# A change to a kernel

A Trainium2 kernel in Tile. Each change is traced through the code before it is run; then its result is given, and at the end why.

## The inputs

From the reference program:

~~~python
D_MODEL = 1024
BATCH = 1
SEQ = 256
DEPTH = 1
CONV_CH = 512
CONV_WIDTH = 31
N_HEADS = 8
N_KV_HEADS = 2
HEAD_DIM = 64
WINDOW = 128
ATTN_BLOCK = 128
N_GROUPS = 4
EXPERTS_PER_GROUP = 8
N_EXPERTS = N_GROUPS * EXPERTS_PER_GROUP
EXPERT_TOP_K = 2
D_FF_EXPERT = 512
MOE_BLOCK = 128
NORM_EPS = 1e-6
Q_DIM = N_HEADS * HEAD_DIM
KV_DIM = N_KV_HEADS * HEAD_DIM
IN_COLS = 2 * CONV_CH + Q_DIM + 2 * KV_DIM + 2 * D_MODEL
GRID_W = 64
CTX_LEN = 256
EPS = 1e-6
AXIS_ROPE_DIM = HEAD_DIM // 2
ROPE_THETA = 10000.0
Q_BLOCK = 128
HY_DIM = D_MODEL // 2
HY_ORDER = 2
HY_SHORT = 3
HY_EMB_BANDS = 16
HY_EMB_DIM = 1 + 2 * HY_EMB_BANDS
HY_FFN = 64
HY_FAST_DECAY = 0.3
HY_SLOW_DECAY = 1.5
HY_TARGET = 1e-2
Q_DIM_2 = N_HEADS * HEAD_DIM
KV_DIM_2 = N_KV_HEADS * HEAD_DIM
HY_COLS = (HY_ORDER + 1) * HY_DIM
GATE_COLS = 2 * D_MODEL
IN_COLS_2 = Q_DIM_2 + 2 * KV_DIM_2 + HY_COLS + GATE_COLS
PEER_HEADS = 8
PEER_N_KEYS = 128
PEER_N_EXPERTS = PEER_N_KEYS * PEER_N_KEYS
PEER_DK = 256
def setup_inputs(seed=0):
    out = dict(first_inputs(seed))
    for name, value in second_inputs(seed + 1).items():
        if name != "x":
            out[name + "_2"] = value
    return out
def setup_inputs(seed=0):
    import zlib
    import numpy as np
    out = dict(_drawn_inputs(seed))
    spreads = {}
    factors = {'g_mix': 2.696,
     'ln_conv_b': 3.033,
     'sinks': 3.08,
     'b_group': 4.952,
     'b_expert': 3.096,
     'norm_mix_g_2': 5.067,
     'norm_ffn_g_2': 23.96,
     'q_norm_g_2': 23.706,
     'k_norm_g_2': 27.862,
     'hy_conv_b_2': 4.854,
     'hf_b1_2': 5.451,
     'hf_b2_2': 5.047,
     'hf_b3_2': 3.728,
     'hf_freq_2': 8.0,
     'final_norm_g_2': 7.849,
     'b_dw': 3.029,
     'ln_conv_g': 4.182}
    for name, (base, spread) in spreads.items():
        noise = np.random.default_rng([zlib.crc32(name.encode()), seed]).standard_normal(out[name].shape)
        drawn = base * np.exp(spread * noise) if base else spread * noise
        out[name] = __import__('jax').numpy.asarray(drawn.astype(out[name].dtype))
    for name, factor in factors.items():
        out[name] = (out[name] * factor).astype(out[name].dtype)
    return out
~~~

## The kernel

This version passes the check below. Parts that the changes do not touch are left out, as marked.

~~~python
import math
from contextlib import ExitStack
import numpy as np
import concourse.bass as bass
import concourse.tile as tile
from concourse import mybir
F32 = mybir.dt.float32
F32R = mybir.dt.float32r
BF = mybir.dt.bfloat16
I32 = mybir.dt.int32
U32 = mybir.dt.uint32
AF = mybir.ActivationFunctionType
# ... lines 13 to 16 left out
D = 1024
S = 256
# ... lines 19 to 22 left out
    o = 0
    for name, n in (("g_mix", 8), ("b_dw", 4), ("w_dw", 124), ("ln_g", 4), ("ln_b", 4),
                    ("g_ffn", 8), ("norm_mix", 8), ("norm_ffn", 8), ("hcw", 36), ("hcb", 12),
                    ("ada_b", 48), ("hfb", 4), ("cc", 16), ("gfin", 8)):
        _CV[name] = (o, n)
        o += n
    return o
NCV = _cv_layout()
_RV = {"sinks": (0, 8), "rb": (8, 36), "qg": (44, 64), "kg": (108, 64)}
NRV = 172
class K:
    NF = 2
    HQ = (0, 2, 3, 3)
    FA = (3, 5, 7)
    F4 = (1, 4, 7, 10, 13)
    def __init__(self, tc, A, out, dbg=None):
        self.tc, self.nc, self.A, self.out, self.dbg = tc, tc.nc, A, out, dbg or {}
        self.n = 0
    def T(self, pool, shape, dt=F32, tag=None, bufs=None):
        self.n += 1
        nm = f"{tag or 't'}_{self.n}"
        kw = {"bufs": bufs} if bufs else {}
        return pool.tile(list(shape), dt, name=nm, tag=tag or nm, **kw)
# ... lines 46 to 51 stand in the diff
        if p is None:
            v = tag[:, :math.prod(shape)]
            if len(shape) == 2:
                v = v.rearrange("p (a b) -> p a b", a=shape[0])
            (eng or self.nc.sync).dma_start(v, src)
            return v
        if self.wrap and self.wi == len(pools):
            self.wpools, self.wrap, self.wi = self.wrap, None, 0
        t = self.T(p, [128, 1024], F32, tag)
        n = 1
        for s in shape:
            n *= s
        v = t[:, :n]
        if len(shape) == 2:
            v = v.rearrange("p (a b) -> p a b", a=shape[0])
        (eng or self.nc.sync).dma_start(v, src)
        return v
    def wsplit(self, w, o=None):
        shp = list(w.shape)
        if o:
            hi, lo = o
        else:
            hi = self.T(self.hp, shp, F32R, "hi")
            lo = self.T(self.hp, shp, F32R, "lo")
        ins = self.nc.scalar.activation(hi, w, AF.Copy)
        self.last_split = self.nc.vector.tensor_tensor(lo, w, hi.bitcast(F32), op=OP.subtract)
        if self.holds:
            h = self.holds.pop(0)
# ... lines 80 to 82 left out
        return hi, lo
# ... lines 84 to 94 left out
    def split(self, pool, src, tag, bufs=None):
        shp = list(src.shape)
        hi = self.T(pool, shp, F32R, tag + "h", bufs)
        lo = self.T(pool, shp, F32R, tag + "l", bufs)
        self.nc.scalar.activation(hi, src, AF.Copy)
        self.nc.vector.tensor_tensor(lo, src, hi.bitcast(F32), op=OP.subtract)
        return hi, lo
    def mm3(self, ps, ah, al, bh, bl, first, last):
        mm = self.nc.tensor.matmul
        ins = mm(ps, ah, bh, start=first, stop=False)
# ... lines 105 to 131 left out
            nc.vector.scalar_tensor_tensor(scr, x, 1.0, x, op0=OP.mult, op1=OP.mult, accum_out=ss)
        else:
            self.last_sq = nc.scalar.activation(scr, x, AF.Square, accum_out=ss)
        if c == 0:
            nc.vector.tensor_scalar(e, ss, 1.0 / D, EPS, op0=OP.mult, op1=OP.add)
        else:
            nc.vector.tensor_scalar(v, ss, 1.0 / D, e, op0=OP.mult, op1=OP.add)
            nc.gpsimd.tensor_tensor(y, v, self.mhalf[:, 0:1], op=OP.pow)
        return self.rq[4]
    def cv(self, name, i=0, n=1):
        o, w = _CV[name]
        return self.cvt[:, o + i:o + i + n]
    def build(self):
        tc, nc, A = self.tc, self.nc, self.A
        with ExitStack() as es:
            keep = es.enter_context(tc.tile_pool(name="keep", bufs=1))
            self.keep = keep
            self.wA = es.enter_context(tc.tile_pool(name="wA", bufs=4))
            self.hp = es.enter_context(tc.tile_pool(name="hp", bufs=3))
            self.pp = es.enter_context(tc.tile_pool(name="pp", bufs=8, space=PSUM))
            self.dp = es.enter_context(tc.tile_pool(name="dp", bufs=1, space=DRAM))
            er = es.enter_context(ExitStack())
# ... lines 154 to 160 stand in the diff
                self.l1 = l1 = pool(e1, "l1")
                self.l2 = pool(e1, "l2")
                ew = ExitStack()
                wB = pool(ew, "wB", 7)
                self.wpools = [(self.wA, "wA")] * 4 + [(wB, "wB")] * 7
                self.h = self.T(l1, [128, 2, D], F32, "h")
                for t in range(2):
                    nc.sync.dma_start(self.h[:, t, :], A["x"][t * 128:(t + 1) * 128, :])
                self.cvt = self.T(l1, [128, NCV], F32, "cv")
                nc.sync.dma_start(self.cvt, A["cvec"])
                self.ident = self.T(keep, [128, 128], F32, "ident")
                nc.scalar.dma_start(self.ident, A["ident"])
                self.mhalf = self.T(keep, [128, 32], F32, "mhalf")
                nc.vector.memset(self.mhalf, -0.5)
                nc.scalar.activation(self.T(keep, [128, 1], F32, "warm"), self.mhalf[:, 0:1], AF.Tanh)
                self.iota = self.T(keep, [128, 128], F32, "iota")
                nc.scalar.dma_start(self.iota, A["iota"].to_broadcast([128, 128]))
                self.rev4 = self.T(keep, [128, 4], F32, "rev4")
                nc.vector.tensor_scalar(self.rev4, self.iota[:, 0:4], -1.0, 4.0, op0=OP.mult, op1=OP.add)
                tri = self.T(l1, [128, 128], F32, "tri")
                nc.scalar.dma_start(tri, A["tri"])
                self.trib, self.oneb = self.T(l1, [128, 128], BF, "trib"), self.T(l1, [128, 128], BF, "oneb")
                self.tri = tri
                self.rv = self.T(l1, [128, NRV], F32, "rv")
                nc.scalar.dma_start(self.rv, A["rvec"].to_broadcast([128, NRV]))
                with ExitStack() as e2:
                    self.m1 = pool(e2, "m1")
                    self.adag = self.ada()
                    self.mix1()
                    self.ada_late()
                with ExitStack() as e2:
                    self.me = pool(e2, "me")
                    self.wE = ExitStack()
                    wC = pool(e2, "wC", 3)
                    self.early = [(self.l2, n) for n in ("kv", "kfc", "kfa0", "kfb0", "kfa1", "kfb1")]
# ... lines 196 to 203 stand in the diff
                    self.m2o = pool(e2, "m2o")
                    self.m2e = ExitStack()
                    self.wpools = [(self.wA, "wA")] * 4 + [(pool(self.m2e, "wD", 3), "wD")] * 3
                    self.m2 = pool(self.m2e, "m2")
                    self.mix2()
                    self.peer_in()
            with ExitStack() as e1:
                self.pb = pool(e1, "pb")
                self.rt = pool(e1, "rt")
                self.gp = pool(e1, "gp", 3)
                self.peer()
    def xT(self, pool, x3, rstd, sc, bi, tag, xr=None, f=None, both=False, x32=None, early=(0,), behind=None):
        nc = self.nc
        fpool = f or pool
        xr = x3 if xr is x3 else self.T(xr or pool, [128, 2, D], F32, "xxr")
        for t in range(2):
            iv = nc.vector.tensor_scalar(xr[:, t, :], x3[:, t, :], rstd[:, t:t + 1], None, op0=OP.mult)
            if behind:
                self.after(iv, behind)
        ia = self.last_sq
        if both:
            hl = self.T(pool, [128, 8, 2, S], F32R, tag)
            hi, lo = hl[:, :, 0], hl[:, :, 1]
        else:
            hi = self.T(pool, [128, 8, S], F32R, tag + "h")
            lo = self.T(pool, [128, 8, S], F32R, tag + "l")
        pv = [self.ps().rearrange("p (a t) -> p a t", a=2) for _ in range(4)]
# ... lines 231 to 237 left out
        holds = [(ia, iv) if e else None for e in early]
        pairs = []
        for k in range(8):
            a, p = k % 2, pv[k % 4][:, k // 4, :]
            if bi:
                if a == 0:
                    f = self.T(fpool, [128, 2, S], F32, "xf", 2)
                i0, ia = ia, nc.scalar.activation(hi[:, k, :], p, AF.Identity, scale=sc(k), bias=bi(k))
# ... lines 246 to 252 left out
                if a:
                    iv = nc.vector.tensor_tensor(lo[:, k - 1:k + 1, :], f, hi[:, k - 1:k + 1, :].bitcast(F32),
                                                 op=OP.subtract)
            else:
                ia = nc.scalar.activation(hi[:, k, :], p, AF.Copy, scale=sc(k))
                iv = nc.vector.scalar_tensor_tensor(lo[:, k, :], p, sc(k), hi[:, k, :].bitcast(F32),
# ... lines 259 to 261 left out
        self.holds = holds + [pairs[q] for q in self.HQ]
# ... lines 263 to 266 left out
        return hl if both else (hi, lo)
    def col_group(self, srcs, xh, xl):
        w = [self.wsplit(self.wload(src, [8, 128])) for src in srcs]
        p = [self.ps()[:, :S] for _ in srcs]
# ... lines 271 to 297 left out
    def ada_late(self):
        for b in self.late:
            self.ada_part(*b)
        self.late = []
    def ada(self):
        nc, A, keep, l1 = self.nc, self.A, self.keep, self.l1
        cst = self.T(l1, [128, 8, 32], F32, "cst")
        nc.vector.memset(cst, 0.0)
        cc = self.cv("cc", 0, 16)
        th = self.T(l1, [128, 16], F32, "cth")
        nc.scalar.activation(th, cc, AF.Tanh, scale=0.5)
        nc.vector.scalar_tensor_tensor(th, th, 1.0, cc, op0=OP.add, op1=OP.mult)
        for i in range(2):
            nc.vector.tensor_scalar(cst[:, :, i], th[:, 8 * i:8 * i + 8], 0.5, None, op0=OP.mult)
        self.modT = self.T(keep, [128, 48, 2], F32, "modT")
        for b in range(4):
            w = []
            for u in range(4):
                w.append(self.wload(A["ada"][4 * b + u].rearrange("p (k c) -> p k c", k=2), [2, 512]))
                if u == 1:
                    p = self.ps()
                if u % 2:
                    for k in range(2 * u - 2, 2 * u + 2):
                        g = k % 4
                        ins = nc.tensor.matmul(p[32 * g:32 * g + 32, :], cst[:, k, :], w[k // 2][:, k % 2, :],
                                               start=k < 4, stop=k >= 4)
                        if b > 1:
                            self.after(ins, self.routed)
                if u == 1 and b < 2:
# ... lines 327 to 333 stand in the diff
    def ada_part(self, b, sx):
        nc = self.nc
        q = self.ps()
        for a in range(4):
            ins = nc.tensor.transpose(q[:, a * 128:(a + 1) * 128], sx[:, a * 128:(a + 1) * 128], self.ident)
            if b > 1:
                self.after(ins, self.gathered_pe)
        for i in range(2):
            nc.vector.tensor_reduce(
                self.modT[:, 4 * b:4 * b + 4, i],
                q.rearrange("p (a g r) -> p a g r", a=4, g=4)[:, :, :, i], axis=AX.X, op=OP.add)
    def ada_end(self):
        self.ada_late()
        self.ma = self.T(self.keep, [128, 3, 8], F32, "ma")
        self.ada_vec(0, 16, 2, ((8, 0, "norm_mix"), (8, 1, "norm_mix")), 0)
        self.nc.vector.tensor_tensor(self.ma[:, 0, :], self.ma[:, 0, :], self.cv("gfin", 0, 8), op=OP.mult)
    def ada_vec(self, lo, hi, n, parts=(), i0=0):
        nc, m = self.nc, self.modT
        nc.vector.tensor_tensor(m[:, lo:hi, 0:n], m[:, lo:hi, 0:n],
                                self.cv("ada_b", lo, hi - lo)[:, :, None].to_broadcast([128, hi - lo, n]), op=OP.add)
        for i, (o, c, nm) in enumerate(parts):
            nc.vector.scalar_tensor_tensor(self.ma[:, i0 + i, :], m[:, o:o + 8, c], 1.0, self.cv(nm, 0, 8),
                                           op0=OP.add, op1=OP.mult)
    def ada_row(self):
# ... lines 358 to 360 left out
        th = self.T(self.hp, [128, D], F32, "lo")
# ... lines 362 to 383 left out
    def mix1(self):
        nc, m1, A = self.nc, self.m1, self.A
        ws = A["ws1"]
        wi = [0]
        def nxt():
            wi[0] += 1
            return ws[wi[0] - 1]
        self.ada_on, self.ada_n, self.ada_to, self.late = False, 0, 8, []
        for c, t in ((0, 0), (1, 0), (0, 1), (1, 1)):
            rstd = self.rms_part(m1, self.h, t, c, "r1", c == 1)
        x32 = self.T(m1, [128, 8, S], F32, "x32")
        xh, xl = self.xT(m1, self.h, rstd, lambda k: self.cv("g_mix", k), None, "x", x32=x32, early=(1,))
        nc.gpsimd.tensor_copy(self.trib, self.tri)
        nc.gpsimd.memset(self.oneb, 1.0)
        vt = self.T(m1, [128, 4, 30 + S], F32, "vt")
        nc.vector.memset(vt[:, :, 0:30], 0.0)
        acc = self.T(m1, [128, 4, S], F32, "acc")
        b2 = self.T(m1, [128, 4], F32, "b2")
# ... lines 402 to 418 left out
        def pace():
            for _ in range(6):
# ... lines 421 to 423 left out
        for i in range(4):
            if i == 1:
                self.pace = pace
            pa = self.col_tile(nxt().rearrange("p (k c) -> p k c", k=8), xh, xl)
            pg = self.col_tile(nxt().rearrange("p (k c) -> p k c", k=8), xh, xl)
            th = self.T(m1, [128, S], F32, "th", 2)
# ... lines 430 to 432 left out
        qT = self.T(m1, [128, 4, S], F32, "qT")
        for j in range(4):
            p = self.col_tile(nxt().rearrange("p (k c) -> p k c", k=8), xh, xl)
            nc.scalar.activation(qT[:, j, :], p, AF.Copy)
        kT = self.T(m1, [128, S], F32, "kT")
        p = self.col_tile(nxt().rearrange("p (k c) -> p k c", k=8), xh, xl)
        nc.scalar.activation(kT, p, AF.Copy)
        v = self.T(m1, [128, 2, 128], F32, "v")
        w = self.wload(nxt().rearrange("p (k c) -> p k c", k=8), [8, 128])
# ... lines 442 to 450 left out
        th = self.T(m1, [128, 16, S], F32, "thg")
        for j in range(16):
            src = nxt().rearrange("p (k c) -> p k c", k=8)
# ... lines 454 to 457 left out
        for g in (cg, self.ag):
            for _ in g:
# ... lines 460 to 462 left out
        mh = self.T(m1, [128, 8, S], F32R, "xh")
        ml = self.T(m1, [128, 8, S], F32R, "xl")
        for jj in range(4):
            for _ in range(2):
                self.ada_step()
            wa = self.wsplit(self.wload(nxt(), [1024]))
# ... lines 469 to 472 left out
        for _ in lg:
            pass
        for jj in range(4):
            wc = self.wsplit(self.wload(nxt(), [1024]))
            self.ada_step()
            for a in range(2):
                j = 2 * jj + a
                self.merge_b(j, wc, a, convh, convl, th[:, j, :], th[:, 8 + j, :], mh, ml, m1)
# ... lines 481 to 484 left out
        def more():
            x = self.T(m1, [128, 2, 2, 512], F32R, "x32")
            return x[:, 0], x[:, 1]
        self.tokmajor_out(nxt, mh, ml, fin, more)
# ... lines 489 to 506 left out
    def tokmajor_out(self, nxt, mh, ml, fin, more):
        def part(w, kk, t, p):
            wh, wl = w
            s = slice(t * 128, (t + 1) * 128)
            for a in range(2):
                k = 2 * kk + a
                self.mm3(p[t], mh[:, k, s], ml[:, k, s], wh[:, a, :], wl[:, a, :], k == 0, k == 7)
        for c in range(2):
            p = [self.ps(), self.ps()]
            ws = []
            for kk in range(4):
                ws.append(self.wsplit(self.wload(nxt().rearrange("p (k c) -> p k c", k=2), [2, 512]),
                                      more() if kk == 3 else None))
                if kk < 2:
                    for t in range(2):
                        part(ws[kk], kk, t, p)
            for t in range(2):
                for kk in (2, 3):
                    part(ws[kk], kk, t, p)
                fin(t, c, p[t])
    def conv_ln(self, acc):
        nc, m1 = self.nc, self.m1
        chl = self.T(m1, [128, 2, 4, S], F32R, "pT")
        ch, cl = chl[:, 0], chl[:, 1]
        yield ch, cl
        ones = self.T(m1, [128, 128], F32, "ones")
# ... lines 533 to 536 left out
        mu = self.T(m1, [128, S], F32, "mu")
# ... lines 538 to 540 left out
        sq = self.T(m1, [128, 4, S], F32, "xxr")
# ... lines 542 to 549 left out
        rs = self.rsqrt(m1, pv, 0.25 / 512, [128, 2])
        dg = self.T(m1, [128, 2, 128], F32, "dg")
# ... lines 552 to 559 left out
        hb = self.T(m1, [128, 8], F32, "hb")
        nc.vector.tensor_scalar(hb[:, 0:4], self.cv("ln_g", 0, 4), 0.5, None, op0=OP.mult)
        nc.vector.tensor_scalar(hb[:, 4:8], self.cv("ln_b", 0, 4), 0.5, None, op0=OP.mult)
        for i in range(4):
            th = self.T(m1, [128, S], F32, "th", 2)
            z = self.T(m1, [128, S], F32, "z", 3)
# ... lines 566 to 571 left out
    def attn1(self, qT, kT, v):
        nc, m1, A = self.nc, self.m1, self.A
        bias = self.T(m1, [128, 8, S], F32, "alibi")
        nc.scalar.dma_start(bias, A["alibi"])
        oh = self.T(m1, [128, 4, S], F32R, "oh")
        ol = self.T(m1, [128, 4, S], F32R, "ol")
        yield oh, ol
        for n in range(2):
# ... lines 580 to 582 left out
            sc = self.T(m1, [128, 8, S], F32, "xxr")
            for jj in range(2):
                pp = [self.ps().rearrange("p (a k) -> p a k", a=2) for _ in range(2)]
# ... lines 586 to 596 left out
            mx = self.T(m1, [128, 8], F32, "mx", 2)
# ... lines 598 to 600 left out
            nm = self.T(m1, [128, 8], F32, "nm", 2)
            nc.vector.tensor_scalar(nm, mx, -1.0, None, op0=OP.mult)
            ds = self.T(m1, [128, 8], F32, "ds", 2)
            nc.vector.tensor_tensor(ds, sk, mx, op=OP.subtract)
            se = self.T(m1, [128, 8], F32, "se", 2)
            nc.scalar.activation(se, ds, AF.Exp)
            sm = self.T(m1, [128, 8], F32, "sm", 2)
# ... lines 608 to 614 left out
            r = self.T(m1, [128, 8], F32, "rc", 2)
# ... lines 616 to 623 left out
            pT = self.T(m1, [128, 2, 8, 128], F32, "pT")
# ... lines 625 to 643 left out
    def moe(self, wC):
        nc, me, A = self.nc, self.me, self.A
# ... lines 646 to 648 left out
        xT = self.T(me, [128, 8, S], F32, "XT", 2)
        pl = [self.ps(), self.ps()]
        pv = [self.ps().rearrange("p (a t) -> p a t", a=2) for _ in range(4)]
# ... lines 652 to 662 left out
        L = self.T(me, [128, 2, 36], F32, "L")
# ... lines 664 to 668 left out
        xh = self.T(me, [128, 2, D], F32R, "xnh")
        xl = self.T(me, [128, 2, D], F32R, "xnl")
# ... lines 671 to 675 left out
        def v(shape, dt=F32):
            return self.T(me, [128] + shape, dt)
        self.ada_on, self.ada_to = True, 16
        for _ in range(8):
# ... lines 680 to 713 left out
        R = v([2, 32])
# ... lines 715 to 717 left out
        def weights():
            if not weighted:
                weighted.append(1)
                first = nc.vector.tensor_copy(cnt, pr[:, 64:96])
                self.after(first, self.last_sel)
                nc.scalar.activation(ge, gd, AF.Exp)
                self.after(nc.vector.tensor_reduce(gs, ge, axis=AX.X, op=OP.add), first)
                nc.vector.reciprocal(pg, gs)
                w2, w1 = v([2, 2]), v([2])
                self.after(tt(w1, tv[:, :, 1], tv[:, :, 0], op=OP.subtract), first)
                nc.scalar.activation(w1, w1, AF.Exp)
                ts(gs, w1, 1.0, None, op0=OP.add)
                nc.vector.reciprocal(gs, gs)
                tt(w2[:, :, 0], gs, pg, op=OP.mult)
                tt(w2[:, :, 1], w2[:, :, 0], w1, op=OP.mult)
                tt(W, M, w2[:, :, 0:1].to_broadcast([128, 2, 32]), op=OP.mult)
                tt(M2, M2, w2[:, :, 1:2].to_broadcast([128, 2, 32]), op=OP.mult)
                tt(W, W, M2, op=OP.add)
                nc.vector.tensor_reduce(cmax, cnt, axis=AX.X, op=OP.max)
                nc.vector.tensor_copy(cmi, cmax)
            return W
        def low():
            prev = self.last_sel
            while parts:
                lk, hk, r, xk = parts.pop(0)
                ins = stt(lk, hk, r, xk, op0=OP.mult, op1=OP.subtract)
                self.after(ins, prev)
                prev = self.last_sel = ins
        self.R, self.W, self.cnt, self.cmi, self.xnh, self.xnl = R, W, cnt, cmi, xh, xl
        wg = A["w_gate"].rearrange("e (p k) f -> e p k f", p=128)
        wu = A["w_up"].rearrange("e (p k) f -> e p k f", p=128)
# ... lines 749 to 766 stand in the diff
                if e < hi:
                    back(e)
                    mid = self.expert_mid(st)
                    if pend:
                        self.combine(*pend)
                        pend = None
                    if e % 2 == 0:
                        sws.append(self.selw(cur[1], e % 4))
                    if e % 4 == 2 and e + 2 < 32:
                        nxt = group(e + 2)
                    back(e, True)
                if e > lo and e % 2 == 0:
# ... lines 779 to 790 stand in the diff
            if self.wrap or bg and steps * 2 >= (e + 1 - e0) * 3 or again and fresh:
                return
            if not bg:
                e0 = e
                self.open_bp()
                bg = self.background()
            fresh = next(bg, True)
            steps += 1
        first = self.gather(R[:, :, 0:4], lambda: weights()[:, :, 0:4], low=low)
        self.ada_end()
        r = self.wi % len(self.wpools)
        pools = self.wpools[r:] + self.wpools[:r] + wC
# ... lines 803 to 829 stand in the diff
                stt(x, cnt, lim, x, op0=OP.is_gt, op1=OP.add)
            nc.vector.tensor_copy(c0, x)
            for sh in (1, 2, 4, 8, 16):
                nc.vector.tensor_copy(c1[:, :sh], c0[:, :sh])
                tt(c1[:, sh:], c0[:, sh:], c0[:, :32 - sh], op=OP.add)
                c0, c1 = c1, c0
            tt(ex, c0, x, op=OP.subtract)
            for j in range(7):
                ts(oh, c0, float(j), None, op0=OP.is_gt)
                stt(oh, ex, float(j), oh, op0=OP.is_le, op1=OP.mult)
                s8 = ov[:, 7 + j, 0:8]
                tt(pr, oh, iota[:, 0:32], op=OP.mult)
                nc.vector.tensor_reduce(s8[:, 0:1], pr, axis=AX.X, op=OP.add)
                ts(bk, ex, -64.0, 64.0 * (j + 1), op0=OP.mult, op1=OP.add)
                tt(bk, bk, oh, op=OP.mult)
                nc.vector.tensor_reduce(s8[:, 1:2], bk, axis=AX.X, op=OP.add)
                nc.vector.tensor_reduce(s8[:, 2:3], oh, axis=AX.X, op=OP.add)
                ts(s8[:, 2:3], s8[:, 2:3], 1000.0, -1000.0, op0=OP.mult, op1=OP.add)
                tt(s8[:, 2:3], s8[:, 2:3], s8[:, 1:2], op=OP.subtract)
                rj, wj = [ov[:, 7 + j, 8 + 2 * i:10 + 2 * i][:, :, None] for i in range(2)]
                for t in range(2):
                    tt(pr, oh, self.R[:, t, :], op=OP.mult)
                    nc.vector.tensor_reduce(rj[:, t, :], pr, axis=AX.X, op=OP.add)
                    tt(pr, oh, self.W[:, t, :], op=OP.mult)
                    nc.vector.tensor_reduce(wj[:, t, :], pr, axis=AX.X, op=OP.add)
                ts(rj, rj, s8[:, 2:3], None, op0=OP.add)
                ei = ov[:, 7 + j, 16:17].bitcast(I32)
                nc.vector.tensor_copy(ei, s8[:, 0:1])
                e = nc.values_load(ei[0:1, 0:1], engines=[mybir.EngineType.SP], min_val=0, max_val=31)
                t = self.T(self.hp, [128, D], F32, "lo")
                XT, sw = self.gather(rj, lambda: wj, [self.T(self.hp, [128, 128], F32R, "lo"), t[:, 0:128], t[:, 512:D]])
                def part(w, a, n):
                    return w[bass.ds(e, 1), :, a:a + n, :].rearrange("a p k f -> p (a k) f")
# ... lines 863 to 869 stand in the diff
        tt = nc.vector.tensor_tensor
        n = R4.shape[2]
        sh = [128, 2, n, 64]
        if own:
            sg, sw = [x.rearrange("p (t e s) -> p t e s", t=2, e=n) for x in own[:2]]
            XT = own[2].rearrange("p (k s) -> p k s", k=8)
        else:
            sg = self.T(me, [128, 2, 4, 64], F32R, "selg", 2)[:, :, 0:n, :]
            sw = self.T(me, [128, 2, 4, 64], F32, "selw", 2)[:, :, 0:n, :]
            XT = self.T(me, [128, 8, 256], F32, "XT", 2)[:, :, 0:64 * n]
        self.last_sel = tt(sg, self.iota[:, None, None, 1:65].to_broadcast(sh), R4[:, :, :, None].to_broadcast(sh), op=OP.is_equal)
        if low:
            low()
        W4 = W4()
        tt(sw, sg.bitcast(F32), W4[:, :, :, None].to_broadcast(sh), op=OP.mult)
        pk = []
        def part(k, t, x, first, last):
            r = sg[:, t].rearrange("p e s -> p (e s)")
            self.gathered_pe = nc.tensor.matmul(pk[k // 2][:, k % 2, :], x[:, t, k * 128:(k + 1) * 128], r,
                                                start=first, stop=last)
        def out(k):
            self.last_act = nc.scalar.activation(XT[:, k, :], pk[k // 2][:, k % 2, :], AF.Copy, scale=self.cv("g_ffn", k))
        def bank():
            pk.append(self.ps().rearrange("p (a s) -> p a s", a=2)[:, :, 0:64 * n])
        if low:
            prev = None
            for t, x in ((0, self.xnh), (1, self.xnh), (0, self.xnl), (1, self.xnl)):
                for k in range(8):
                    if len(pk) <= k // 2:
                        bank()
                    last = x is self.xnl and t == 1
                    part(k, t, x, prev is None or x is self.xnh and t == 0 and k % 2 == 0,
                         last and k % 2 == 1)
                    if prev:
                        self.after(self.gathered_pe, prev)
                    prev = self.gathered_pe
                    if last and k % 2:
                        out(k - 1)
                        out(k)
        else:
            for k2 in range(4):
                bank()
                for k in (2 * k2, 2 * k2 + 1):
                    for t in range(2):
                        part(k, t, self.xnh, t == 0, False)
                        part(k, t, self.xnl, False, t == 1)
                for k in (2 * k2, 2 * k2 + 1):
                    out(k)
        return XT, sw
    def selw(self, sw, i, n=2):
        nc, me = self.nc, self.me
        s2 = self.T(me, [128, 2, 2, 64], F32, "sel2", 2)
        for a in range(2):
            nc.vector.tensor_copy(s2[:, :, a, :], sw[:, :, i + (1 - a if n == 2 else 0), :])
        p = self.ps().rearrange("p (o t) -> p o t", o=2)
        for o in range(2):
            for t in range(2):
                src = sw[:, t, i:i + 2, :] if o == 0 and n == 2 else s2[:, t]
                nc.tensor.transpose(p[:, o, t * 128:(t + 1) * 128], src.rearrange("p a s -> p (a s)"), self.ident)
        o = self.T(me, [128, 2, S], F32R, "selwT", 2)
        nc.vector.tensor_scalar(o, p, 0.0, None, op0=OP.not_equal)
        w = self.T(me, [128, 2], F32, "slotw", 3)
        nc.vector.tensor_reduce(w, p, axis=AX.X, op=OP.add)
# ... lines 933 to 943 stand in the diff
                    nc.tensor.matmul(p[64 * s:64 * s + 64, :], XT[:, k, :], w[s][:, a, :],
                                     start=k == 0, stop=k == 7)
        ex = self.T(me, [128, 512], F32, "ex", 2)
        nc.scalar.activation(ex, p, AF.Copy)
        return ex
    def expert_mid(self, ex):
        nc, me = self.nc, self.me
        p = self.ps().rearrange("p (j s) -> p j s", j=4)
        for j in range(4):
            nc.tensor.transpose(p[:, j, :], ex[:, j::4], self.ident)
        th = self.T(me, [128, 4, 64], F32, "eth")
        nc.scalar.activation(th, p[:, :, 0:64], AF.Tanh, scale=0.5)
        nc.vector.scalar_tensor_tensor(th, th, 1.0, p[:, :, 0:64], op0=OP.add, op1=OP.mult)
        m = self.T(me, [128, 4, 64], F32, "em", 2)
        nc.vector.scalar_tensor_tensor(m, th, 0.5, p[:, :, 64:128], op0=OP.mult, op1=OP.mult)
        return m
    def expert_down(self, m, d, odd, sw, y=None):
        nc, me = self.nc, self.me
        p = self.ps()
        for j in range(4):
            w = self.wload(d(j), [1024])
            for s in (odd, 1 - odd):
                r = 64 * (s ^ odd)
                nc.tensor.matmul(p[r:r + 64, :], m[:, j, :], w[:, 512 * s:512 * s + 512], start=j == 0, stop=j == 3)
        if y is None:
            y = [self.T(me, [128, 2, 512], F32R, "ey" + n) for n in "hl"]
        for s in range(2):
            r = slice(64 * (s ^ odd), 64 * (s ^ odd) + 64)
            w = sw[1][r, s:s + 1]
            nc.scalar.activation(y[0][r, s, :], p[r, :], AF.Copy, scale=w)
            nc.vector.scalar_tensor_tensor(y[1][r, s, :], p[r, :], w, y[0][r, s, :].bitcast(F32),
                                           op0=OP.mult, op1=OP.subtract)
        return y
    def combine(self, y, sw, n=2):
        nc = self.nc
        for t in range(2):
            for s in range(2):
                r = slice(0, 128) if n == 2 else slice(64 * s, 64 * s + 64)
                p = self.ps()
                for i in range(2):
                    nc.tensor.matmul(p, sw[0][r, s, t * 128:(t + 1) * 128], y[i][r, s, :], start=i == 0, stop=i == 1)
                hh = self.h[:, t, s * 512:(s + 1) * 512]
                nc.vector.tensor_tensor(hh, hh, p, op=OP.add)
    def background(self):
        nc, A, l1, hp = self.nc, self.A, self.l2, self.hp
        bp = self.bp
# ... lines 990 to 992 left out
        cx, ss = [], self.T(bp, [128, 2], F32, "css")
        for t in range(2):
            c = self.T(hp, [128, D], F32, "hi")
            nc.scalar.dma_start(c, A["ctx"][t * 128:(t + 1) * 128, :])
            sq = self.T(hp, [128, D], F32, "lo")
# ... lines 998 to 1001 left out
        rs = self.rsqrt(bp, ss, 1.0 / D, [128, 2])
# ... lines 1003 to 1006 left out
        for k2 in range(4):
            if k2 % 2 == 0:
                hc.append(self.T(hp, [128, 4, S], F32, "lo"))
# ... lines 1010 to 1019 left out
        kc = self.T(bp, [128, 2, 128], F32, "sa", 1)
        for i in range(2):
            w = self.T(hp, [128, 8, 128], F32, "hi")
# ... lines 1023 to 1031 left out
        sq = self.T(bp, [128, 2, 128], F32, "sn", 1)
        nc.scalar.activation(sq, kc, AF.Square)
        s4 = self.T(bp, [128, 4], F32, "kcs")
        nc.vector.tensor_reduce(s4, sq.rearrange("p t (h d) -> p (t h) d", h=2), axis=AX.X, op=OP.add)
        r4 = self.rsqrt(bp, s4, 1.0 / 64, [128, 4], tag="rs4")
# ... lines 1037 to 1046 left out
        zT = self.T(bp, [33, S], F32, "zT")
        nc.scalar.dma_start(zT, A["zT"])
        wf = self.T(bp, [64, 192], F32, "wf")
        nc.scalar.dma_start(wf, A["hfw"])
        hb = self.cv("hfb", 0, 4)[0:64]
        cur, w = zT, wf[0:33, 0:64]
        for i in range(3):
            p = self.ps()[0:64, :S]
            nc.tensor.matmul(p, w, cur, start=True, stop=True)
            a = self.T(bp, [64, S], F32, "sa", 1)
            n = self.T(bp, [64, S], F32, "sn", 1)
# ... lines 1058 to 1063 left out
            cur = self.T(bp, [64, S], F32, "sh", 2)
            nc.scalar.activation(cur, a, AF.Sin)
            if i < 2:
                w = wf[:, 64 * (i + 1):64 * (i + 2)]
            yield True
        dec = self.T(bp, [128, 2, 512], F32, "dec")
        nc.scalar.dma_start(dec, A["decay"])
        FK = self.T(bp, [128, 2, 640], F32, "FK")
        nc.scalar.dma_start(FK, A["dftk"])
        ones = self.T(bp, [128, 128], F32, "ones")
# ... lines 1074 to 1076 left out
        for o in range(2):
            rsk = self.T(hp, [128, 2, 512], F32, "lo")
            rn, sk = rsk[:, 0], rsk[:, 1]
            nc.scalar.dma_start(sk, A["skip"][o:o + 1, :].to_broadcast([128, 512]))
            ab = self.T(bp, [128, 512], F32, "ab", 1)
            fb = []
            w4 = self.T(hp, [64, 2, 512], F32, "hi")
            nc.scalar.dma_start(w4, A["hfw4"][:, 1024 * o:1024 * o + 1024].rearrange("p (a c) -> p a c", a=2))
            for dr in range(2):
                f = self.T(hp, [128, 2, 512], F32, "hi")
                for t in range(2):
                    p = self.ps()
                    nc.tensor.matmul(p, cur[:, t * 128:(t + 1) * 128], w4[:, dr, :], start=True, stop=True)
# ... lines 1090 to 1094 left out
                    else:
                        aa = self.T(bp, [128, 512], F32, "aa", 1)
# ... lines 1097 to 1104 left out
            sm = self.T(hp, [128, 2, 512], F32, "lo")
            df = self.T(hp, [128, 2, 512], F32, "lo")
# ... lines 1107 to 1121 left out
    def mix2(self):
# ... lines 1123 to 1125 left out
        wi = [0]
        def nxt():
            wi[0] += 1
            return ws[wi[0] - 1]
# ... lines 1130 to 1134 left out
        for t in range(2):
            o = slice(t, t + 1)
            scr = self.T(self.hp, [128, D], F32, "lo")
# ... lines 1138 to 1146 left out
            last = nc.gpsimd.tensor_tensor(rs[:, o], v[:, o], self.mhalf[:, o], op=OP.pow)
# ... lines 1148 to 1159 left out
        for u in range(4):
            wh, wl = self.wsplit(self.wload(nxt().rearrange("p (k c) -> p k c", k=2), [2, 512]))
# ... lines 1162 to 1169 left out
        for u in range(2):
            wh, wl = self.wsplit(self.wload(nxt().rearrange("p (k c) -> p k c", k=4), [4, 256]))
# ... lines 1172 to 1200 left out
        late = []
        for i in range(12):
            p = self.col_tile(nxt().rearrange("p (k c) -> p k c", k=8), xh, xl)
            if len(late) > 1 or late and i > 7:
                turn(*late.pop(0))
# ... lines 1206 to 1210 left out
            if i < 8:
                late.append((i, z))
# ... lines 1213 to 1217 left out
        for j in range(16):
# ... lines 1219 to 1222 left out
            p = self.col_tile(nxt().rearrange("p (k c) -> p k c", k=8), xh, xl)
            nc.scalar.activation(th[:, j, :], p, AF.Tanh, scale=0.5)
        self.pace = None
        for _ in ag:
# ... lines 1227 to 1229 left out
        for jj in range(4):
            wa = self.wsplit(self.wload(nxt(), [1024]))
# ... lines 1232 to 1235 left out
        for _ in hg:
            pass
        hh, hl = self.hy
        for jj in range(4):
            wh = self.wsplit(self.wload(nxt(), [1024]))
# ... lines 1241 to 1246 left out
        self.m2e.close()
        self.wpools = [(self.wA, "wA")]
# ... lines 1249 to 1259 left out
        self.tokmajor_out(nxt, mh, ml, fin, more)
    def attn2(self, qk, rope):
# ... lines 1262 to 1291 left out
        for _ in range(4):
# ... lines 1293 to 1344 left out
        for i in range(len(units) + 3):
            if i > 2:
                values(*units[i - 3], pT.pop(i - 3))
            if 1 < i <= len(units) + 1:
                pT[i - 2] = turn(P.pop(i - 2))
# ... lines 1350 to 1400 left out
    NB = [16, 8, 8, 4, 4, 2, 2, 2] + [1] * 8
# ... lines 1402 to 1414 left out
    def peer(self):
# ... lines 1416 to 1429 left out
        late = None
# ... lines 1431 to 1435 left out
        first = dict(enumerate(self.col_group([A["wq"][m].rearrange("p (k c) -> p k c", k=8) for m in range(self.NF)],
                                              xh, xl)))
        x32 = self.T(self.px, [128, 8, S], F32, "x32")
        for m in range(16):
# ... lines 1440 to 1443 left out
            if m in first:
                p = first[m]
# ... lines 1446 to 1449 left out
            if late:
                score(*late)
            late = (m, q, kt[:, m % 8, :])
            if m == 4:
                tt(x32, xh.bitcast(F32), xl.bitcast(F32), op=OP.add)
        score(*late)
        for _ in range(3):
# ... lines 1457 to 1459 left out
        self.wpools = [(self.wA, "wA")] * 4 + [(self.hp, "hi")] * 3 + [(self.hp, "lo")] * 3
        self.wi = 0
# ... lines 1462 to 1483 left out
        for c in range(128):
            if c < self.C0:
                for _ in range(2 if c < 12 else 1):
                    next(rg, 0)
            else:
                if c == self.C0:
                    for _ in rg:
# ... lines 1491 to 1504 left out
        acc = [self.ps()[:, :S] for _ in range(8)]
# ... lines 1506 to 1540 left out
        for _ in ga:
# ... lines 1542 to 1603 left out
    def gathered(self):
# ... lines 1605 to 1617 left out
        def add(i):
            nonlocal acc
            s, j = i // J, i % J
            t, a, w = buf.pop(i)[:, D:], self.ga[:, s, j:j + 1], self.gw[:, s, j:j + 1]
# ... lines 1622 to 1642 left out
    def routing(self, halves, Sc):
# ... lines 1644 to 1678 left out
        for t in range(2):
# ... lines 1680 to 1711 left out
            st = [sum(self.NB[:i]) for i in range(9)]
            ts(fa, p, float(st[1]), None, op0=OP.is_ge)
            for i in range(2, 8):
                stt(fa, p, float(st[i]), fa, op0=OP.is_ge, op1=OP.add)
            yield
            ts(fb, p, float(st[8] - 1), 0.0, op0=OP.subtract, op1=OP.max)
            tt(bf["a"], fa, fb, op=OP.add)
            ts(fb, p, float(st[1]), float(self.NB[0] // self.NB[1]), op0=OP.is_ge, op1=OP.mult)
            for i in range(2, 9):
                stt(fb, p, float(st[i]), fb, op0=OP.is_ge, op1=OP.add)
# ... lines 1722 to 1726 left out
            ts(fb, p, float(st[8]), 0.0, op0=OP.subtract, op1=OP.max)
# ... lines 1728 to 1762 left out
    def gbuild(self, B):
# ... lines 1764 to 1786 left out
        nxt = [prep(0)]
        def step(i, c0):
            l, r = nxt[0]
# ... lines 1790 to 1792 left out
            nxt[0] = prep(i + 1)
# ... lines 1794 to 1804 left out
def _consts():
# ... lines 1806 to 1810 left out
    lo, hi = math.log(1e-2) / 1.5, math.log(1e-2) / 0.3
    deltas = np.abs(np.linspace(lo, hi, 512, dtype=np.float32))
# ... lines 1813 to 1846 left out
    tiles = []
# ... lines 1848 to 1920 left out
    tiles = rows_k(q2, 2) + rows_k(w2[:, 512:768], 4)
# ... lines 1922 to 1950 left out
~~~

## The check

Each version is built for the chip and then run in the instruction-level simulator with its race detector on. The run must end, and the outputs must be finite and agree with the reference within bounds. A version can fail by a data race, a semaphore race, a deadlock, NaN or inf, wrong values, a read of memory that it has not written, or a refusal by the build. The simulator fills memory that was never written with NaN and refuses most reads of bytes that still belong to an earlier tile. Tile gives a tile its slot at its first write; tiles of one tag take their slots in the order in which the code first writes them, while other ready work may be reordered; a deadlock over slots is found when the kernel is built.

## Change 1, to the kernel above

~~~diff
--- before.py
+++ after.py
@@ -46,6 +46,8 @@
     def ps(self, dt=F32):
         return self.T(self.pp, [128, 512], dt, "ps")
     def wload(self, src, shape, eng=None):
+        if self.ahead:
+            return self.ahead.pop(0)
         pools = self.wpools
         p, tag = pools[self.wi % len(pools)]
         self.wi += 1
@@ -154,7 +156,7 @@
             self.rpool = lambda n: er.enter_context(tc.tile_pool(name=n, bufs=1, side="right"))
             self.wi = 0
             self.pace = self.wrap = self.pe_hold = None
-            self.holds = []
+            self.holds, self.ahead = [], []
             def pool(st, name, bufs=1):
                 return st.enter_context(tc.tile_pool(name=name, bufs=bufs, reuse_waits="tile"))
             with ExitStack() as e1:
@@ -196,8 +198,12 @@
                     self.early += [(pool(self.wE, "wE", 4), "wE")] * 4 + [(self.hp, "hi")] * 3 + [(self.hp, "lo")] * 3
                     def late():
                         self.wE.close()
-                        self.bp = pool(e2, "bp")
-                    self.open_bp = late
+                        self.bpe = e2.enter_context(ExitStack())
+                        self.bp = pool(self.bpe, "bp")
+                    def branch():
+                        self.bpe.close()
+                        return pool(e2, "wF")
+                    self.open_bp, self.open_wf = late, branch
                     self.moe([(wC, "wC")] * 3)
                 ew.close()
                 with ExitStack() as e2:
@@ -327,7 +333,7 @@
                     self.ada_late()
                 if u < 3:
                     yield
-            sx = self.T(self.m1 if b < 2 else self.me, [128, 512], F32, "adas", 2)
+            sx = self.T(*((self.m1, [128, 512], F32, "adas") if b < 2 else (self.me, [128, 512], F32, "ex")), 2)
             nc.scalar.activation(sx, p, AF.Copy)
             self.late.append((b, sx))
             yield
@@ -749,18 +755,18 @@
         wd = A["w_down"].rearrange("e (p j) d -> e p j d", p=128)
         def gu(e):
             return [lambda kq, w=w: w[e][:, 2 * kq:2 * kq + 2, :] for w in (wg, wu)]
-        def experts(lo, hi, pre=None, cur=None):
+        def experts(lo, hi, cur=None, pend=None):
             def group(e):
                 return self.gather(R[:, :, e:e + 4], lambda: weights()[:, :, e:e + 4])
             bb = nc.cur_bb
             traced = len(bb.bb.instructions)
             cur = nxt = cur or group(lo)
-            sws, mid, pend, y = [], None, None, None
+            sws, mid, y = [], None, None
             for e in range(lo, hi + 1):
                 if e < hi:
                     if e % 4 == 0 and e > lo:
                         cur = nxt
-                    st = self.expert_up(*gu(e), cur[0][:, :, (e % 4) * 64:(e % 4) * 64 + 64], pre if e == lo else None)
+                    st = self.expert_up(*gu(e), cur[0][:, :, (e % 4) * 64:(e % 4) * 64 + 64])
                 if e > lo:
                     y = self.expert_down(mid, lambda j: wd[e - 1][:, j, :], (e - 1) % 2, sws[0],
                                          y if e % 2 == 0 else None)
@@ -779,12 +785,13 @@
                     if pend:
                         self.combine(*pend)
                     pend = y, sws.pop(0)
-            self.combine(*pend)
+            if hi == 32:
+                self.combine(*pend)
             q = [i for i in bb.bb.instructions[traced:] if i.engine == mybir.EngineType.PE]
             for i, j in zip(q, q[1:]):
                 self.tc.add_manual_dep(j, i.name, mybir.DependencyInfo(
                     mybir.DependencyClass.NoSync, mybir.DependencyReason.DATA), reason="issue order")
-            return nxt
+            return nxt, pend
         bg, steps, fresh, e0 = None, 0, False, 0
         def back(e, again=False):
             nonlocal bg, steps, fresh, e0
@@ -803,27 +810,29 @@
         self.wi = 0
         self.wpools = 2 * (pools + self.early)
         self.wrap = pools
-        cur = experts(0, 28, cur=first)
+        cur, pend = experts(0, 28, first)
         for _ in bg:
             pass
         many = nc.values_load(cmi[0:1, 0:1], min_val=0, max_val=S)
         pools = self.wpools
         self.wi = 0
-        pre = [self.up_load(*gu(28), kq) for kq in range(4)]
-        self.wpools = pools[-3:]
-        self.overflow(many, wg, wu, wd)
-        self.wpools, self.wi = pools, 8
+        wf = self.open_wf()
+        self.wpools = pools + [(wf, "wG%d" % i) for i in range(3)]
+        ahead = [w for e, n in ((28, 4), (29, 4)) for kq in range(n) for w in self.up_load(*gu(e), kq)]
+        self.wpools = [(wf, "wF%d" % i) for i in range(2)]
+        self.overflow(many, wg, wu, wd, self.T(wf, [128, 1024], F32, "wG2"))
+        self.wpools, self.wi, self.ahead = pools, 0, ahead
         self.gf = self.T(self.hp, [128, D], F32, "hi")
         nc.sync.dma_start(self.gf, A["gfin"].to_broadcast([128, D]))
         self.gf2 = self.T(self.hp, [128, D], F32, "hi")
         nc.vector.tensor_tensor(self.gf2, self.gf, self.gf, op=OP.mult)
-        experts(28, 32, pre, cur)
-    def overflow(self, many, wg, wu, wd):
+        experts(28, 32, cur, pend)
+    def overflow(self, many, wg, wu, wd, ov):
         nc, me = self.nc, self.me
         tt, ts, stt = nc.vector.tensor_tensor, nc.vector.tensor_scalar, nc.vector.scalar_tensor_tensor
         with self.tc.If(many > 64):
             cnt, iota = self.cnt, self.iota
-            ov = self.T(self.hp, [128, 32, 32], F32, "hi")
+            ov = ov.rearrange("p (a b) -> p a b", a=32)
             x, c0, c1, ex, oh, pr, bk = [ov[:, i, :] for i in range(7)]
             ts(x, cnt, 64.0, None, op0=OP.is_gt)
             for lim in (128.0, 192.0):
@@ -863,7 +872,8 @@
                 st = self.expert_up(lambda kq: part(wg, 2 * kq, 2), lambda kq: part(wu, 2 * kq, 2), XT)
                 m = self.expert_mid(st)
                 sw = self.selw(sw, 0, 1)
-                y = self.expert_down(m, lambda i: part(wd, i, 1).rearrange("p k f -> p (k f)"), 0, sw)
+                y = [self.T(self.hp, [128, 2, 512], F32R, "hi") for _ in range(2)]
+                self.expert_down(m, lambda i: part(wd, i, 1).rearrange("p k f -> p (k f)"), 0, sw, y)
                 self.combine(y, sw, 1)
     def gather(self, R4, W4, own=None, low=None):
         nc, me = self.nc, self.me
@@ -933,11 +943,11 @@
         return o, w
     def up_load(self, g, u, kq):
         return [self.wload(f(kq), [2, 512]) for f in (g, u)]
-    def expert_up(self, g, u, XT, pre=None):
+    def expert_up(self, g, u, XT):
         nc, me = self.nc, self.me
         p = self.ps()
         for kq in range(4):
-            w = pre[kq] if pre else self.up_load(g, u, kq)
+            w = self.up_load(g, u, kq)
             for a in range(2):
                 k = 2 * kq + a
                 for s in range(2):
~~~

### Trace

1. The hunks, in order.
- `wload`: returns a preloaded view from `self.ahead` before touching `wi` or `wrap`.
- `build`: `self.ahead = []`.
- `late`/`branch`: `bp` gets its own stack `bpe`; `open_wf` closes it and opens pool `wF` (bufs 1).
- `ada`: `sx` for b ≥ 2 moves from tag "adas" to tag "ex" of `me`, 2 slots, [128, 512] F32.
- `experts`: loses `pre`, takes and returns `pend`; last `combine` only when `hi == 32`.
- `moe` tail: 16 preloads (was 8) over `pools` plus wG0..wG2; the branch loads through wF0, wF1; `ov` is a tile of tag "wG2", created outside the `If`.
- `overflow`: `ov` passed in; `y` comes from `hp` tag "hi".
- `expert_up`: always calls `up_load`.

2. The ring. `pools = self.wpools[r:] + self.wpools[:r] + wC` has 4 wA + 7 wB + 3 wC = 14 entries, given `[(self.wA, "wA")] * 4 + [(wB, "wB")] * 7`. The first pass runs over 2 × (14 + 16) = 60 entries, then `self.wpools, self.wrap, self.wi = self.wrap, None, 0`. Experts 0..27 load 8 + 4 = 12 tiles each, 336 > 60, so the wrap has happened and `pools` at the tail is the 14-entry list. With three wG tags the list has 17 entries.

3. The preloads. 2 experts × 4 kq × 2 = 16 `wload` calls, `wi` 0..15. Indices 0..13 take all 4 wA, 7 wB, 3 wC slots; 14 takes wG0, 15 takes wG1. Index 16 (wG2) is not reached, so does `ov` collide with a preload? No: the `ov` tile is the only one of tag "wG2". Do the 14 slots free up? Their earlier tenants are read by matmuls of experts ≤ 27, all traced before; `expert_down` for expert 27 runs at e = 28 of the first call. They free without the branch.

4. Does the branch need a held slot? Inside it `self.wpools = [(wf, "wF0"), (wf, "wF1")]`. `wi` is 16 on entry, 16 % 2 = 0. In `expert_up`, each kq loads g into wF0 and u into wF1, both read by that kq's matmuls, so two slots are live at most. `expert_down` alternates one tile at a time. `self.ahead` is still empty here, since `self.wpools, self.wi, self.ahead = pools, 0, ahead` follows the call; the branch loads its own weights. No wA, wB or wC slot is requested.

5. Pop order after the branch. `experts(28, 32)`: e = 28 has `expert_up` only (`e > lo` false), popping 8 views, expert 28's g, u per kq. e = 29 runs `expert_up` first, popping the last 8, expert 29's. Then `expert_down` for expert 28 finds `ahead` empty and loads at `wi` = 0, into `pools[0..3]`, whose tenants (expert 28, kq 0, 1) were read at e = 28. Between these, `gather`, `selw`, `combine` call no `wload`, and `back` calls `next(bg, True)` on an exhausted generator. Each popped view has shape [2, 512] as asked.

6. The carried `pend`. At e = 28 of the first call: `y` of experts 26, 27 is finished, `pend = y, sws.pop(0)`, not combined. It holds "eyh", "eyl" (one slot each in `me`), one "selwT" of 2 and one "slotw" of 3. Would the branch ask for "eyh"/"eyl"? It now passes `y` from "hi", so `if y is None` is skipped. The branch's `selw` takes "selwT": `sws` is empty after the pop, so one slot is held and one rotates over j = 0..6. After the branch, e = 28 runs `if pend: self.combine(*pend)` before `sws.append(self.selw(...))` and before e = 29's `expert_down` allocates new "eyh". At e = 32, `hi == 32` combines the last pair. The additions `tensor_tensor(hh, hh, p, op=OP.add)` only change order, a rounding effect.

7. `hp` slots in the branch. "hi" has 3 slots: `ov` has left, `y` takes 2 per j, both read by `combine(y, sw, 1)` of the same j. `gf`, `gf2` are allocated after the branch. With odd = 0, `y[i][r, s, :]` is written for rows 0:64 at s = 0 and 64:128 at s = 1; `combine` with n = 1 reads `slice(64 * s, 64 * s + 64)` at s, exactly those bytes. ScalarE and VectorE write F32R tiles in SBUF, the same forms as the "ey" tiles, [128, 2, 512] = 4 KiB, the size of the tag's other tiles.

8. `ov` created outside, touched only inside the `If`. First access: `ts(x, cnt, 64.0, ...)` writes row 0; `c0` comes from `x`; `c1` is written whole by the copy and the add; `ex`, `oh`, `pr`, `bk` are written before being read; rows 7 + j get `s8[0:3]`, `rj`, `wj`, `ei` written first. `rearrange("p (a b) -> p a b", a=32)` of 1024 gives [32, 32]. If the branch is skipped nothing reads `ov`. How Tile places the release of such a tile, the Trainium skill does not say; no later tile of tag "wG2" waits on it in the printed lines.

9. Tag "ex" shared with `sx`. For b = 2: `sx` written, appended to `late`, consumed by `ada_late` at `u == 1`'s branch (condition continues in left-out context) or at `ada_end`. If b = 2 and b = 3 both wait, two tiles hold both slots: 2 ≤ 2. Their readers are the transposes in `ada_part`, after `self.gathered_pe`. The order in `moe` is 8 ada steps, first `gather`, `ada_end()`, then `experts`. So the first `ex` of `expert_up` is written after both `sx` are read by instructions that depend on no expert output. No cycle forms. The body of `ada_step` is left out.

10. Space. Per partition, `wF` holds wG0, wG1, wG2, wF0, wF1 = 5 × 4 KiB = 20 KiB. It replaces `bp`: dec 4096, FK 5120, ab 2048, aa 2048, sa 1024, sn 1024, sh 2048, zT 1024, wf 768, ones 512 = 19712 bytes plus small and left-out tiles. `wF` is 20480, 768 more than that printed sum, while dropping "adas" from `me` returns 2 × 2048 = 4096. The net is a decrease. `bpe` is the latest pool on `e2`, so closing it is in stack order.

11. Reuse of `bp` bytes by `wF`. `for _ in bg: pass` finishes tracing the background before `open_wf()`. Both pools use `reuse_waits="tile"`, which puts the wait for the earlier tenants on the new tiles. Background results kept for later go to `l2` (`l1 = self.l2`); those lines are partly left out. No semaphore is written by hand anywhere in the diff.

12. Weighing. No printed line gives a slot cycle, a wrong weight or an unwritten read. The remaining possible faults, in order: a build refusal or slot deadlock around `ov` and the tiles held across the `If`; a race on the `bp`-to-`wF` handover. The riskiest new access is the deferred `combine(*pend)` reading "eyh"/"eyl" after the branch, closed by `y = [self.T(self.hp, [128, 2, 512], F32R, "hi") ...]`, which keeps the branch off those slots. The forecast is a pass.

Verdict before the run: it passes the check (chance of passing: 77 in 100).

### Result

The version deadlocked.

~~~text
DeadlockException: Deadlock detected!
Tile wC_1419_6464 (needed by I-6465, InstDMACopy from kernel.py::69) is waiting for a slot of tag 'wC' of pool 'wC' (bufs=3); all of that tag's slots are held by wC_1140_5079, wC_1141_5081, wC_1142_5083.
Tile wA_1405_6417 (needed by I-6418, InstDMACopy from kernel.py::69) is waiting for a slot of tag 'wA' of pool 'wA' (bufs=4); all of that tag's slots are held by wA_1132_5063, wA_1133_5065, wA_1134_5067, wA_1135_5069.
Tile wB_1402_6405 (needed by I-6406, InstDMACopy from kernel.py::69) is waiting for a slot of tag 'wB' of pool 'wB' (bufs=7); all of that tag's slots are held by wB_1129_5057, wB_1130_5059, wB_1131_5061, wB_1136_5071, wB_1137_5073, wB_1138_5075, wB_1139_5077.
Tile selwT_1167_5237 (needed by I-5090, BassTileConditionalBlock from kernel.py::833) is waiting for a slot of tag 'selwT' of pool 'me' (bufs=2); only 1 of that tag's slots is held (by selwT_1091_4881), but this control-flow block can't start until as many are free as its body uses.
If the tiles on a line above must be live at the same time, raise bufs= for their tag or give some of them another tag.
  line 1957, in kernel: with tile.TileContext(nc, schedule_with_timeline_sim=True) as tc:
~~~

## Trying a fix

The conditional block needs tag 'selwT' of pool 'me' (bufs=2). One slot is held by selwT_1091_4881, and the block cannot start until as many are free as its body uses. The body calls `self.selw(sw, 0, 1)` for j = 0..6, so it uses both. The held tile is in the change's carried `pend`: `if hi == 32` skips the first call's last `combine`, and its only remaining reader is traced after the block. Block and release wait on each other. The wA, wB and wC lines follow: their 4 + 7 + 3 held slots are preloads read after the block. The carried tile needs a slot outside the block's count. A separate one-slot tag for n = 1 supplies it and keeps the deferral; a third selwT slot might be claimed by the body too.

~~~diff
--- before.py
+++ after.py
@@ -937,5 +937,5 @@
                 src = sw[:, t, i:i + 2, :] if o == 0 and n == 2 else s2[:, t]
                 nc.tensor.transpose(p[:, o, t * 128:(t + 1) * 128], src.rearrange("p a s -> p (a s)"), self.ident)
-        o = self.T(me, [128, 2, S], F32R, "selwT", 2)
+        o = self.T(me, [128, 2, S], F32R, *(("selwT", 2) if n == 2 else ("selwV", 1)))
         nc.vector.tensor_scalar(o, p, 0.0, None, op0=OP.not_equal)
         w = self.T(me, [128, 2], F32, "slotw", 3)
~~~

The block no longer asks for selwT, and selwV is free when it starts; each j frees it through its own `combine`. The carried slotw and ey tiles need no slot of the block: slotw was last read in `expert_down`, ey is not requested there. The new tag costs 2 KiB in `me`, against 4 KiB returned by adas and 768 bytes more for wF by the printed sum. A fault around `ov`, created outside the block, could still be hidden. A pass is likely. Chance of passing: 80 in 100.

The patched version passed the check.

The pass bears out that taking the branch's tile off selwT lets the block start, with `slotw` still shared and `ov` still created outside; it does not show whether a third selwT slot would have served. The patch cures the fault for the check and keeps the deferred `combine`; it was not run on a chip. It gives up 2 KiB of `me` and any overlap of two branch tiles.

## Why change 1 failed

The deciding rule is the message's own: a control-flow block starts only when each tag that its body allocates from has as many free slots as the body's new tiles use, so a tile of such a tag that the body does not use, held from before the block and freed after it, counts against the body. Before the change, the unconditional `self.combine(*pend)` at the end of the first `experts` call was traced ahead of the `If` and freed the tile.

On a chip. The build stops while the instructions are being ordered, so no program exists and nothing reaches a chip.

The trace in hindsight. Step 6 found the contended tag and closed it wrongly: "so one slot is held and one rotates over j = 0..6". It assumed, unchecked, that slots inside an `If` are handed out tile by tile as in straight code. An `If` body is scheduled as one unit, so the slots free at entry had to be compared with the number that the body uses, here both slots of the tag. The change itself moved `y` off "eyh" and "eyl", which the carried pair holds, but left the block's "selwT" on the tag that the same pair holds. "slotw" was no such danger: its last reads are in `expert_down`, before the block, and the patched version still shares it.

Step 12's "No printed line gives a slot cycle" does not stand. It ranked first a build refusal or deadlock "around `ov` and the tiles held across the `If`": the second half is the fault, but no tile was named. The first half is not a fault for the check, since the patched version passed with `ov` still created outside. Its claim that the risk of the deferred `combine(*pend)` was closed by the new `y` is also wrong, since that call reads the carried "selwT" tile too. Step 9 is also wrong that the condition for `ada_late` "continues in left-out context": the printed `if u == 1 and b < 2:` is complete and is false for b = 2, so in the printed lines both `sx` tiles wait for `ada_end`. Its two slots still suffice. The counts of steps 2, 3, 5 and 10 hold.

To carry over. When a change defers a tile's last reader to after a `tc.If` block, list every tag the block's body allocates and check that the slots left free at entry cover the body's whole rotation, not just one tile at a time.
